# Separate semaphore for the spatial-weight load, and a new slot placement for the x1 squares, the x1 rsqrt and the next block's normalisation

A Trainium2 kernel in raw Bass, reviewed for correctness before it was run.

## The reference

~~~python
import jax, jax.numpy as jnp
from jax import lax
import numpy as np
D_MODEL = 1024
BATCH = 1
SEQ = 2048
DEPTH = 1
MIX_WIDTH = D_MODEL
WIDTH_A = MIX_WIDTH // 2
WIDTH_B = MIX_WIDTH - WIDTH_A
HEADS_A = 4
HEAD_DIM_A = WIDTH_A // HEADS_A
GROUPS_B = 4
CHUNK = 128
CONV_K = 3
PLE_DIM = 256
EPS = 1e-6
SPLITS = [WIDTH_A, WIDTH_A, WIDTH_A, WIDTH_B, WIDTH_B, WIDTH_B, WIDTH_B]
PROJ_WIDTH = sum(SPLITS)
kernel_name = "hybrid_sgu_shortconv_ple_trunk"
def rmsnorm(x, g):
    xf = x.astype(jnp.float32)
    y = xf * lax.rsqrt(jnp.mean(xf * xf, axis=-1, keepdims=True) + EPS)
    return (y * g.astype(jnp.float32)).astype(x.dtype)
def layernorm(x, g, b):
    xf = x.astype(jnp.float32)
    mu = jnp.mean(xf, axis=-1, keepdims=True)
    xc = xf - mu
    var = jnp.mean(xc * xc, axis=-1, keepdims=True)
    y = xc * lax.rsqrt(var + EPS)
    return (y * g.astype(jnp.float32) + b.astype(jnp.float32)).astype(x.dtype)
def spatial_gating(u, v, ln_g, ln_b, w_s, b_s):
    bsz, s_len, _ = v.shape
    n_chunks = s_len // CHUNK
    v = layernorm(v, ln_g, ln_b)
    vh = v.reshape(bsz, n_chunks, CHUNK, HEADS_A, HEAD_DIM_A)
    mask = jnp.tril(jnp.ones((CHUNK, CHUNK), dtype=w_s.dtype))
    ws = w_s * mask[None]
    mixed = jnp.einsum('hts,bnshd->bnthd', ws, vh)
    mixed = mixed + jnp.transpose(b_s)[None, None, :, :, None]
    return u * mixed.reshape(bsz, s_len, WIDTH_A)
def gated_short_conv(h, gate_b, gate_c, conv_w):
    s_len = h.shape[1]
    xc = gate_c * h
    xp = jnp.pad(xc, ((0, 0), (CONV_K - 1, 0), (0, 0)))
    y = xp[:, 0:s_len] * conv_w[:, 0]
    for k in range(1, CONV_K):
        y = y + xp[:, k:k + s_len] * conv_w[:, k]
    return gate_b * y
def setup_inputs(seed: int = 0) -> dict:
    key = jax.random.key(seed)
    ks = jax.random.split(key, 16)
    f32 = jnp.float32
    x = jax.random.normal(ks[0], (BATCH, SEQ, D_MODEL), f32)
    p = jax.random.normal(ks[1], (DEPTH, BATCH, SEQ, PLE_DIM), f32)
    norm_g = 1.0 + 0.02 * jax.random.normal(ks[2], (DEPTH, D_MODEL), f32)
    w_in = jax.random.normal(ks[3], (DEPTH, D_MODEL, PROJ_WIDTH), f32) * D_MODEL ** -0.5
    ln_v_g = 1.0 + 0.02 * jax.random.normal(ks[4], (DEPTH, WIDTH_A), f32)
    ln_v_b = 0.02 * jax.random.normal(ks[5], (DEPTH, WIDTH_A), f32)
    w_s = 0.5 * jax.random.normal(ks[6], (DEPTH, HEADS_A, CHUNK, CHUNK), f32) * CHUNK ** -0.5
    b_s = 1.0 + 0.1 * jax.random.normal(ks[7], (DEPTH, HEADS_A, CHUNK), f32)
    conv_w = jax.random.normal(ks[8], (DEPTH, WIDTH_B, CONV_K), f32) * CONV_K ** -0.5
    w_out = jax.random.normal(ks[9], (DEPTH, MIX_WIDTH, D_MODEL), f32) * MIX_WIDTH ** -0.5
    ple_norm_g = 1.0 + 0.02 * jax.random.normal(ks[10], (DEPTH, D_MODEL), f32)
    w_ple_gate = jax.random.normal(ks[11], (DEPTH, D_MODEL, D_MODEL), f32) * D_MODEL ** -0.5
    w_ple_proj = 0.5 * jax.random.normal(ks[12], (DEPTH, PLE_DIM, D_MODEL), f32) * PLE_DIM ** -0.5
    final_g = 1.0 + 0.02 * jax.random.normal(ks[13], (D_MODEL,), f32)
    return {"x": x, "p": p, "norm_g": norm_g, "w_in": w_in, "ln_v_g": ln_v_g,
            "ln_v_b": ln_v_b, "w_s": w_s, "b_s": b_s, "conv_w": conv_w,
            "w_out": w_out, "ple_norm_g": ple_norm_g, "w_ple_gate": w_ple_gate,
            "w_ple_proj": w_ple_proj, "final_g": final_g}
def reference(x, p, norm_g, w_in, ln_v_g, ln_v_b, w_s, b_s, conv_w, w_out,
              ple_norm_g, w_ple_gate, w_ple_proj, final_g):
    split_idx = list(np.cumsum(SPLITS)[:-1])
    for i in range(DEPTH):
        hn = rmsnorm(x, norm_g[i])
        proj = hn @ w_in[i]
        u_a, v_a, z_a, h_b, gb, gc, z_b = jnp.split(proj, split_idx, axis=-1)
        out_a = spatial_gating(u_a, v_a, ln_v_g[i], ln_v_b[i], w_s[i], b_s[i]) * jax.nn.silu(z_a)
        out_b = gated_short_conv(h_b, gb, gc, conv_w[i]) * jax.nn.silu(z_b)
        x = x + jnp.concatenate([out_a, out_b], axis=-1) @ w_out[i]
        gate = jax.nn.sigmoid(rmsnorm(x, ple_norm_g[i]) @ w_ple_gate[i])
        x = x + gate * (p[i] @ w_ple_proj[i])
    return rmsnorm(x, final_g)
_drawn_inputs = setup_inputs
def setup_inputs(seed=0):
    import zlib
    import numpy as np
    out = dict(_drawn_inputs(seed))
    spreads = {}
    factors = {'norm_g': 3.172,
     'ln_v_g': 64.0,
     'ln_v_b': 64.0,
     'ple_norm_g': 64.0,
     'final_g': 7.519,
     'p': 7.726,
     'b_s': 5.361,
     'w_ple_gate': 8.0,
     'w_ple_proj': 7.731}
    for name, (base, spread) in spreads.items():
        noise = np.random.default_rng([zlib.crc32(name.encode()), seed]).standard_normal(out[name].shape)
        drawn = base * np.exp(spread * noise) if base else spread * noise
        out[name] = __import__('jax').numpy.asarray(drawn.astype(out[name].dtype))
    for name, factor in factors.items():
        out[name] = (out[name] * factor).astype(out[name].dtype)
    return out
~~~

## The kernel before

This version passed the check below.

Parts that the change does not touch are left out, as marked.

~~~python
from contextlib import ExitStack
import concourse.bass as bass
from concourse import mybir
P = 128
HALF = 512
F32 = mybir.dt.float32
F32R = mybir.dt.float32r
I32 = mybir.dt.int32
BF16 = mybir.dt.bfloat16
ALU = mybir.AluOpType
ACT = mybir.ActivationFunctionType
EPS = 1e-6
RSQRT_MAGIC = 0x5F3759DF
NEWTON_ROUNDS = 3
V0, T0, O0, G0, UNITS = 0, 4, 28, 36, 46
Q = 4 * UNITS
PARTS = ("z_a", "u", "h", "gate_c", "gate_b", "z_b")
O_CHUNKS = ((4, 5), (6, 7), (0, 1), (2, 3))
def unit_kind(u):
    if u < T0:
        return "V", 0, u
    if u < O0:
# ... lines 23 to 25 left out
    half, part = divmod(u - G0, 5)
    return ("P", half, 0) if part == 0 else ("G", half, part - 1)
READERS = (["act"] * 4 + ["dve", "dve", "act", "dve", "dve", "dve"] * 4 + ["dve"] * 8 + ["act"] * 16)
ACC_BANKS = 6
ACT_READS = READERS.count("act")
DVE_READS = READERS.count("dve")
def acc_index(u, tile):
# ... lines 33 to 37 left out
    if kind == "O":
        return 28 + 4 * a + tile
    return 36 + 8 * a + (4 if kind == "G" else 0) + tile
def bank_of(n):
    return (n if n < 8 else n + 2) % ACC_BANKS
def unit_of(n):
    return max(u for u in range(UNITS) if n in (acc_index(u, 0), acc_index(u, 3)) or acc_index(u, 0) < n < acc_index(u, 3))
def reads_through(n):
    return READERS[:n + 1].count(READERS[n])
READ_FIRST = (32, 36, 46)
JOBS_AFTER = {
# ... lines 49 to 60 left out
JOBS = sum(len(v) for v in JOBS_AFTER.values())
PRO_JOBS = 10
def jobs_of(last):
    return [(u, job) for u in sorted(JOBS_AFTER) for job in JOBS_AFTER[u] if not (last and job[0] == "xt")]
def build(nc, x, p, norm_g, w_in, ln_v_g, ln_v_b, w_s, b_s, conv_w, w_out, ple_norm_g, w_ple_gate,
# ... lines 66 to 70 left out
    KC = d // P
    TILES = HALF // P
    BLOCKS = seq // HALF
    KP = ple // P
# ... lines 75 to 85 left out
    with ExitStack() as ctx:
        def sb(name, shape, dt):
            return ctx.enter_context(nc.sbuf_tensor(name, shape, dt))
        def sem(name):
            return ctx.enter_context(nc.semaphore(name))
# ... lines 91 to 98 left out
        wst_hi = sb("wst_hi", [P, heads, P], F32R)
        wst_lo = sb("wst_lo", [P, heads, P], F32R)
        w_hi = sb("w_hi", [P, 2, 2 * HALF], F32R)
        w_lo = sb("w_lo", [P, 2, 2 * HALF], F32R)
        ones_r = sb("ones_r", [P, P], F32R)
        w_raw = sb("w_raw", [P, 2, 2 * HALF], F32)
        x_in = sb("x_in", [P, 2, d], F32)
        x_res = sb("x_res", [P, TILES, d], F32)
        norm_b = sb("norm_b", [P, d], F32)
        final_b = sb("final_b", [P, d], F32)
        uz = sb("uz", [P, TILES, HALF], F32)
        v_raw = sb("v_raw", [P, TILES, HALF], F32)
        mix_add = sb("mix_add", [P, heads, P], F32)
        p_nat = sb("p_nat", [P, TILES, ple], F32)
        ident = sb("ident", [P, P], F32)
        xc = sb("xc", [P, HALF + 2], F32)
        xc_tail = sb("xc_tail", [P, heads, 2], F32)
        conv = sb("conv", [P, HALF], F32)
        h_copy = sb("h_copy", [P, HALF], F32)
        gate = sb("gate", [P, 2, HALF], F32)
        branch = sb("branch", [P, 2, HALF], F32)
        square = sb("square", [P, d], BF16)
        ln_g_c = sb("ln_g_c", [P, heads], F32)
        ln_b_c = sb("ln_b_c", [P, heads], F32)
        conv_c = sb("conv_c", [P, heads, 3], F32)
        ple_c = sb("ple_c", [P, KC], F32)
        bn = sb("bn", [P, TILES, 6], F32)
        mean_var = sb("mean_var", [P, TILES, 2], F32)
        sums = sb("sums", [P, 16], F32)
        var = sb("var", [P, 16], F32)
        shifted = sb("shifted", [P, 16], I32)
        rstd = sb("rstd", [P, 16], F32)
        newton = sb("newton", [P, 16], F32)
        warm = sb("warm", [P, 2], F32)
        C_V, C_X, C_X1, C_X2 = 0, 4, 8, 12
        acc = ctx.enter_context(nc.psum_tensor("acc", [P, ACC_BANKS, HALF], F32))
        small = ctx.enter_context(nc.psum_tensor("small", [P, 2, HALF], F32))
        w_landed = [sem("w_landed0"), sem("w_landed1")]
        x_first_landed = [sem(f"x_first_landed{i}") for i in range(TILES)]
        x_in_landed = [sem("x_in_landed0"), sem("x_in_landed1")]
        x_res_landed = sem("x_res_landed")
        p_landed = sem("p_landed")
        norm_landed = sem("norm_landed")
        const_landed = sem("const_landed")
        out_stored = sem("out_stored")
        quarters = sem("quarters")
        mix_done = sem("mix_done")
        xt_done = sem("xt_done")
        pt_done = sem("pt_done")
        x1t_done = sem("x1t_done")
        wst_done = sem("wst_done")
        w_hi_ready = sem("w_hi_ready")
        acc_read_act = sem("acc_read_act")
        sigmoid_ready = sem("sigmoid_ready")
        branch_hi_ready = sem("branch_hi_ready")
        v_hi_ready = sem("v_hi_ready")
        small_hi_ready = sem("small_hi_ready")
        squares_done = sem("squares_done")
        w_lo_ready = sem("w_lo_ready")
        acc_read_dve = sem("acc_read_dve")
        small_read = sem("small_read")
        v_norm_ready = sem("v_norm_ready")
        v_lo_ready = sem("v_lo_ready")
        branch_ready = sem("branch_ready")
        branch_lo_ready = sem("branch_lo_ready")
        xn_ready = sem("xn_ready")
        x2_ready = sem("x2_ready")
        y_ready = sem("y_ready")
        rstd_ready = sem("rstd_ready")
        vec_step = sem("vec_step")
        ident_ready = sem("ident_ready")
        masked = sem("masked")
        pool_set = sem("pool_set")
        VEC_PRO, VEC_BLOCK = 23, 92
        EVENTS_PRO, EVENTS = 2, 5
        block = ctx.enter_context(nc.Block())
        def w_source(u):
            kind, a, part = unit_kind(u % UNITS)
            if kind == "V":
                return w_in_k[:, 2 * part:2 * part + 2, COLUMN0["v"]:COLUMN0["v"] + HALF]
            if kind == "T":
                c = COLUMN0[PARTS[part]] + a * P
                return w_in_k[:, :, c:c + P]
            cols = slice(a * HALF, (a + 1) * HALF)
            if kind == "O":
                k = O_CHUNKS[part][0]
                return w_out_k[:, k:k + 2, cols]
            if kind == "P":
                return w_proj_k[:, :, cols]
            return w_gate_k[:, 2 * part:2 * part + 2, cols]
        def w_view(t, u):
            k = KC if unit_kind(u % UNITS)[0] == "T" else 2
            return t[:, u % 2, :].rearrange("p (k n) -> p k n", k=k)
        def quarter(b, u, tile=3):
            return b * Q + 4 * u + tile + 1
        def event(b, e):
            return b * EVENTS + EVENTS_PRO + e + 1
        def over_blocks(eng, body):
            with eng.Fori(0, BLOCKS - 1) as b:
                body(b, False)
            body(BLOCKS - 1, True)
        @block.sync
        def _(sp):
            def load_w(b, u):
                if not (isinstance(b, int) and b == 0 and u < 2):
                    sp.wait_ge(w_lo_ready, b * UNITS + u - 1)
                sp.dma_start(w_view(w_raw, u), w_source(u)).then_inc(w_landed[u % 2], 16)
            sp.sem_inc(out_stored, 16 * TILES)
            for i in range(TILES):
                sp.dma_start(x_res[:, i, :], x_tiles[0, i]).then_inc(x_first_landed[i], 16)
                if i == 1:
                    sp.dma_start(norm_b[:, :], norm_g[0:1, :].to_broadcast([P, d])).then_inc(norm_landed, 16)
            load_w(0, 0)
            load_w(0, 1)
            sp.dma_start(uz[:, 0, :].rearrange("t (h s) -> t h s", h=heads),
                         w_s[0].rearrange("h t s -> t h s")).then_inc(const_landed, 16)
            sp.dma_start(uz[:, 1, :], b_s.rearrange("l h t -> l (h t)").to_broadcast([P, heads * P])).then_inc(const_landed, 16)
            load_w(0, 2)
            with nc.allow_non_contiguous_dma(reason="a few hundred parameters, once"):
                sp.dma_start(ln_g_c[:, :], ln_v_g[0].rearrange("(h p) -> p h", p=P)).then_inc(const_landed, 16)
                sp.dma_start(ln_b_c[:, :], ln_v_b[0].rearrange("(h p) -> p h", p=P)).then_inc(const_landed, 16)
                sp.dma_start(conv_c[:, :, :], conv_w[0].rearrange("(h p) k -> p h k", p=P)).then_inc(const_landed, 16)
                sp.dma_start(ple_c[:, :], ple_norm_g[0].rearrange("(k p) -> p k", p=P)).then_inc(const_landed, 16)
            load_w(0, 3)
            sp.dma_start(final_b[:, :], final_g.rearrange("(l n) -> l n", l=1).to_broadcast([P, d])).then_inc(const_landed, 16)
            for u in range(4, 8):
                load_w(0, u)
            def body(b, last):
                for u in range(8, UNITS if last else UNITS + 8):
                    load_w(b, u)
                    if u == 12:
                        sp.wait_ge(out_stored, (b + 1) * (16 * TILES))
                        sp.wait_ge(xt_done, b * 8 + 8)
                        sp.dma_start(x_res[:, :, :], x_block[b]).then_inc(x_res_landed, 16)
                        sp.dma_start(p_nat[:, :, :], p_block[b]).then_inc(p_landed, 16)
                    if u == 8 and not last:
                        for i in (0, 1):
                            sp.wait_ge(xt_done, b * 8 + 6 + 2 * i)
                            sp.dma_start(x_in[:, i, :], x_tiles[b + 1, i]).then_inc(x_in_landed[i], 16)
                    if u in (31, 33) and not last:
                        i = 2 if u == 31 else 3
                        sp.wait_ge(xt_done, b * 8 + 8 + 2 * (i - 1))
                        sp.dma_start(x_in[:, i % 2, :], x_tiles[b + 1, i]).then_inc(x_in_landed[i % 2], 16)
                for i in range(TILES):
                    sp.wait_ge(y_ready, b * TILES + i + 1)
                    sp.dma_start(out_tiles[b, i], x_res[:, i, :]).then_inc(out_stored, 16)
            over_blocks(sp, body)
            sp.wait_ge(out_stored, (BLOCKS + 1) * TILES * 16)
        @block.gpsimd
        def _(pool):
            pool.memset(warm[:, 0:1], 0.0).then_inc(pool_set, 1)
            pool.memset(ident[:, :], 0.0).then_inc(pool_set, 1)
            pool.memset(xc_tail[:, :, :], 0.0).then_inc(pool_set, 1)
            pool.wait_ge(pool_set, 3)
            pool.affine_select(out=ident[:, :], in_=ident[:, :], compare_op=ALU.not_equal, fill=1.0, base=0,
                               pattern=[[-1, P]], channel_multiplier=1).then_inc(ident_ready, 1)
            for u in (0, 1):
                pool.wait_ge(w_hi_ready, u + 1)
                pool.tensor_tensor(w_lo[:, u, :], w_raw[:, u, :], w_hi[:, u, :].bitcast(F32),
                                   ALU.subtract).then_inc(w_lo_ready, 1)
            pool.wait_ge(const_landed, 16 * 7)
            wsn = uz[:, 0, :].rearrange("t (h s) -> t h s", h=heads)
            pool.affine_select(out=wsn, in_=wsn, compare_op=ALU.is_ge, fill=0.0, base=0,
                               pattern=[[0, heads], [-1, P]], channel_multiplier=1).then_inc(masked, 1)
        @block.tensor
        def _(pe):
            def product(ps, left_hi, left_lo, right_hi, right_lo, first, last):
                pe.matmul(ps, left_hi, right_hi, start=first, stop=False)
                pe.matmul(ps, left_hi, right_lo, start=False, stop=False)
                return pe.matmul(ps, left_lo, right_hi, start=False, stop=last)
            def wait_bank(b, u, n):
                before = [m for m in range(n) if bank_of(m) == bank_of(n)]
                if before:
                    m = before[-1]
                    if unit_of(m) <= u - 3:
                        return
                    if READERS[m] == "act":
                        pe.wait_ge(acc_read_act, b * ACT_READS + reads_through(m))
                    else:
                        pe.wait_ge(acc_read_dve, b * DVE_READS + reads_through(m))
                    return
                m = max(m for m in range(len(READERS)) if bank_of(m) == bank_of(n))
                if unit_of(m) > UNITS + u - 3 and not (isinstance(b, int) and b == 0):
                    pe.wait_ge(acc_read_act, b * ACT_READS + reads_through(m) - ACT_READS)
            def unit(b, u, tiles=range(TILES)):
                kind, a, part = unit_kind(u)
                pe.wait_ge(w_lo_ready, b * UNITS + u + 1)
                hi, lo = w_view(w_hi, u), w_view(w_lo, u)
                if kind == "T":
                    n = acc_index(u, 0)
                    wait_bank(b, u, n)
                    for k in range(KC):
                        ins = product(acc[:, bank_of(n), :], hi[:, k, :], lo[:, k, :],
                                      hn_hi[:, k, :], hn_lo[:, k, :], k == 0, k == KC - 1)
                        if k % 2:
                            ins.then_inc(quarters, 1)
                    return
                left_hi, left_lo, k0, first, last = {
                    "V": (hn_hi, hn_lo, 2 * part, part == 0, part == 3),
                    "O": (mix_hi, mix_lo, O_CHUNKS[part][0], part == 0, part == 3),
                    "P": (pt_hi, pt_lo, 0, True, True),
                    "G": (x1_hi, x1_lo, 2 * part, part == 0, part == 3),
                }[kind]
                for i in tiles:
                    n = acc_index(u, i)
# ... lines 304 to 338 left out
            def body(b, last):
                index = {job: n for n, (_, job) in enumerate(jobs_of(last))}
                def small_count(job):
                    return b * JOBS + PRO_JOBS + index[job] + 1
                for u in range(1, UNITS if last else UNITS + 1):
                    if u == UNITS:
                        pe.wait_ge(small_read, b * JOBS + PRO_JOBS + JOBS)
# ... lines 346 to 354 left out
                    unit(b, u)
                    for job in JOBS_AFTER.get(u, ()):
                        if job not in index:
                            continue
# ... lines 359 to 373 left out
                        elif what == "pt":
                            pe.wait_ge(p_landed, b * 16 + 16)
                            transposes(n % 2, [p_nat[:, t, i * P:(i + 1) * P] for t in range(TILES)], pt_done)
                        else:
                            pe.wait_ge(acc_read_dve, b * DVE_READS + reads_through(28 + 4 * half + i))
                            transposes(n % 2, [x_res[:, i, (4 * half + k) * P:(4 * half + k + 1) * P]
# ... lines 380 to 382 left out
        def _(act):
            def sigmoid_table():
                act.activation(warm[:, 1:2], warm[:, 0:1], ACT.Sigmoid)
            def split_hi(b, u):
# ... lines 387 to 389 left out
                if unit_kind(u % UNITS)[0] == "G":
                    k = 2 * unit_kind(u)[2]
                    for kk in range(2):
                        ins = act.activation(w_view(w_hi, u)[:, kk, :], w_view(w_raw, u)[:, kk, :], ACT.Copy,
                                             scale=ple_c[:, k + kk:k + kk + 1])
                else:
                    ins = act.activation(w_hi[:, u % 2, :], w_raw[:, u % 2, :], ACT.Copy)
                ins.then_inc(w_hi_ready, 1)
# ... lines 398 to 401 left out
            def x2_squares(b, last, i):
                act.wait_ge(x2_ready, b * 8 + 4 + i + 1)
                squares(x_res[:, i, :], C_X2 + i, b * 12 + 4 + (4 if last else 8) + i)
            def small_hi(bank, target):
                k = target.shape[1]
# ... lines 407 to 426 left out
            PRO_HI, HI_JOBS = 9, JOBS - heads
            def body(b, last):
                jobs = jobs_of(last)
                sigmoid_table()
                for slot in range(4, 50):
                    if slot not in READ_FIRST and (not last or slot + 1 < UNITS):
                        split_hi(b, slot + 1)
                    kind, a, part = unit_kind(slot - 1) if slot <= UNITS else ("end", 0, 0)
                    if slot == 4:
                        for i in range(TILES):
                            act.wait_ge(quarters, quarter(b, 3, i))
                            act.activation(v_raw[:, i, :], acc[:, bank_of(acc_index(3, i)), :], ACT.Copy).then_inc(acc_read_act, 1)
                    if kind == "T":
                        bank = acc[:, bank_of(acc_index(slot - 1, 0)), :]
                        what = PARTS[part]
                        if what in ("z_a", "z_b"):
                            g = 0 if what == "z_a" else 1
                            act.wait_ge(quarters, quarter(b, slot - 1))
                            if a:
                                if g == 0:
                                    act.wait_ge(acc_read_dve, b * DVE_READS + 5 * (a - 1) + 2)
                                else:
                                    act.wait_ge(branch_ready, b * 8 + a)
                            act.activation(gate[:, g, :], bank, ACT.Sigmoid).then_inc(sigmoid_ready, 1)
# ... lines 451 to 458 left out
                        if what == "z_b":
                            act.wait_ge(branch_ready, b * 8 + a + 1)
                            act.activation(mix_hi[:, 4 + a, :], branch[:, a % 2, :], ACT.Copy).then_inc(branch_hi_ready, 1)
                    if kind == "P":
                        for i in range(TILES):
                            act.wait_ge(quarters, quarter(b, slot - 1, i))
                            act.activation((uz, v_raw)[a][:, i, :], acc[:, bank_of(acc_index(slot - 1, i)), :],
                                           ACT.Copy).then_inc(acc_read_act, 1)
                    if kind == "G" and part == 3:
                        if a == 0:
                            act.wait_ge(rstd_ready, event(b, 1 if last else 3))
                        for i in range(TILES):
                            act.wait_ge(quarters, quarter(b, slot - 1, i))
                            if 4 * a + i >= 2:
                                act.wait_ge(x2_ready, b * 8 + 4 * a + i - 1)
                            act.activation(gate[:, i % 2, :], acc[:, bank_of(acc_index(slot - 1, i)), :],
                                           ACT.Sigmoid, scale=rstd[:, C_X1 + i:C_X1 + i + 1]).then_inc(acc_read_act, 1)
                            if last and a and i:
                                x2_squares(b, last, i - 1)
                    if slot in READ_FIRST and (not last or slot + 1 < UNITS):
                        split_hi(b, slot + 1)
                    for n, (u, (what, i, half)) in enumerate(jobs):
                        if u != slot - 1:
                            continue
                        if what == "mix":
                            act.wait_ge(branch_ready, b * 8 + 4 + i + 1)
                            act.activation(mix_hi[:, i, :], branch[:, i % 2, :], ACT.Copy).then_inc(branch_hi_ready, 1)
                        elif what == "xt":
                            act.wait_ge(xt_done, b * 8 + 8 + 2 * i + half + 1)
                            small_hi(n % 2, hn_part(hn_hi, i, half))
                        elif what == "pt":
                            act.wait_ge(pt_done, b * KP + i + 1)
                            small_hi(n % 2, pt_hi[:, i:i + 1, :])
                        else:
                            act.wait_ge(x1t_done, b * 8 + 4 * half + i + 1)
                            small_hi(n % 2, hn_part(x1_hi, i, half))
                    if slot == 10 and not last:
                        for i in (0, 1):
                            act.wait_ge(x_in_landed[i], (b * 2 + 1) * 16)
                            squares(x_in[:, i, :], C_X + i, b * 12 + 4 + i)
                    if slot == 34 and not last:
                        for i in (2, 3):
                            act.wait_ge(x_in_landed[i % 2], (b * 2 + 2) * 16)
                            squares(x_in[:, i % 2, :], C_X + i, b * 12 + 4 + i)
                    if slot == 37:
                        for i in range(TILES):
                            act.wait_ge(acc_read_dve, b * DVE_READS + 25 + i)
                            squares(x_res[:, i, :], C_X1 + i, b * 12 + 4 + (0 if last else 4) + i)
                    if slot == 47:
                        for i in range(TILES - 1 if last else 0, TILES):
                            x2_squares(b, last, i)
            over_blocks(act, body)
        @block.vector
        def _(dve):
            steps = [0]
            def mark(ins):
                steps[0] += 1
                ins.then_inc(vec_step, 1)
            def step(b, ins):
                mark(ins)
                wait_steps(b)
            def wait_steps(b):
                if b is None:
                    dve.wait_ge(vec_step, steps[0])
                else:
                    dve.wait_ge(vec_step, b * VEC_BLOCK + VEC_PRO + steps[0])
            def split_lo(b, u):
                dve.wait_ge(w_hi_ready, b * UNITS + u + 1)
                if unit_kind(u % UNITS)[0] == "G":
                    k = 2 * unit_kind(u)[2]
                    for kk in range(2):
                        ins = dve.scalar_tensor_tensor(
                            out=w_view(w_lo, u)[:, kk, :], in0=w_view(w_raw, u)[:, kk, :],
                            scalar=ple_c[:, k + kk:k + kk + 1], in1=w_view(w_hi, u)[:, kk, :].bitcast(F32),
                            op0=ALU.mult, op1=ALU.subtract)
                else:
                    ins = dve.tensor_tensor(w_lo[:, u % 2, :], w_raw[:, u % 2, :],
                                            w_hi[:, u % 2, :].bitcast(F32), ALU.subtract)
                ins.then_inc(w_lo_ready, 1)
            def small_lo(bank, hi, lo):
                k = lo.shape[1]
                dve.tensor_tensor(lo, small[:, bank, :].rearrange("p (k n) -> p k n", k=k),
                                  hi.bitcast(F32), ALU.subtract).then_inc(small_read, 1)
            def hn_part(t, i, half):
                return t[:, 4 * half:4 * half + 4, i * P:(i + 1) * P]
            def mean_squares(b, c0, c1):
                step(b, dve.tensor_scalar(var[:, c0:c1], sums[:, c0:c1], 1.0 / d, EPS, ALU.mult, ALU.add))
            def rsqrt(b, c0, c1):
                y, v, t = (m[:, c0:c1] for m in (rstd, var, newton))
                step(b, dve.tensor_scalar(shifted[:, c0:c1], v.bitcast(I32), 1, None, ALU.logical_shift_right))
                step(b, dve.tensor_scalar(y.bitcast(I32), shifted[:, c0:c1], -1.0, float(RSQRT_MAGIC),
                                          ALU.mult, ALU.add))
                for r in range(NEWTON_ROUNDS):
                    step(b, dve.scalar_tensor_tensor(out=t, in0=y, scalar=-0.5, in1=y, op0=ALU.mult, op1=ALU.mult))
                    step(b, dve.tensor_tensor(t, t, v, ALU.mult))
                    ins = dve.scalar_tensor_tensor(out=y, in0=t, scalar=1.5, in1=y, op0=ALU.add, op1=ALU.mult)
                    if r < NEWTON_ROUNDS - 1:
                        step(b, ins)
                ins.then_inc(rstd_ready, 1)
            def normalise_x(tile, i):
                dve.scalar_tensor_tensor(out=tile, in0=tile, scalar=rstd[:, C_X + i:C_X + i + 1], in1=norm_b[:, :],
                                         op0=ALU.mult, op1=ALU.mult).then_inc(xn_ready, 1)
            def first_lo(i):
                for half in range(2):
                    dve.wait_ge(small_hi_ready, 2 * i + half + 1)
                    small_lo(half, hn_part(hn_hi, i, half), hn_part(hn_lo, i, half))
            step(None, dve.memset(ones_r[:, :].bitcast(F32), 1.0))
            for pair in range(2):
                c0 = C_X + 2 * pair
                dve.wait_ge(squares_done, 2 * pair + 2)
                mean_squares(None, c0, c0 + 2)
                rsqrt(None, c0, c0 + 2)
                if pair == 0:
                    dve.wait_ge(norm_landed, 16)
                    dve.wait_ge(rstd_ready, 1)
                    normalise_x(x_res[:, 0, :], 0)
                    normalise_x(x_res[:, 1, :], 1)
            dve.wait_ge(rstd_ready, 2)
            first_lo(0)
            normalise_x(x_res[:, 2, :], 2)
            first_lo(1)
            normalise_x(x_res[:, 3, :], 3)
            first_lo(2)
            first_lo(3)
            dve.wait_ge(w_lo_ready, 2)
            dve.wait_ge(small_hi_ready, 9)
            small_lo(0, wst_hi[:, :, :], wst_lo[:, :, :])
            for u in range(2, 5):
                split_lo(0, u)
                if u == 2:
                    dve.wait_ge(wst_done, 2)
                    dve.wait_ge(const_landed, 16 * 7)
                    for h in range(heads):
                        ins = dve.scalar_tensor_tensor(
                            out=mix_add[:, h, :], in0=small[:, 1, h * P:(h + 1) * P], scalar=ln_b_c[:, h:h + 1],
                            in1=uz[:, 1, h * P:(h + 1) * P], op0=ALU.mult, op1=ALU.add)
                    ins.then_inc(small_read, 1)
            assert steps[0] == VEC_PRO
            PRO_HI, HI_JOBS = 9, JOBS - heads
            def body(b, last):
                steps[0] = 0
                jobs = jobs_of(last)
                for slot in range(4, 50):
                    if slot not in READ_FIRST and (not last or slot + 1 < UNITS):
                        split_lo(b, slot + 1)
                    kind, a, part = unit_kind(slot - 1) if slot <= UNITS else ("end", 0, 0)
                    if slot == 4:
                        for i in range(TILES):
                            dve.wait_ge(acc_read_act, b * ACT_READS + i + 1)
                            if i:
                                wait_steps(b)
                            mark(dve.bn_stats(bn[:, i, :], v_raw[:, i, :]))
                            if i:
                                mark(dve.bn_aggr(mean_var[:, i - 1, :], bn[:, i - 1, :]))
                        wait_steps(b)
                        mark(dve.tensor_scalar(var[:, C_V:C_V + 3], mean_var[:, 0:3, 1], EPS, None, ALU.add))
                        mark(dve.bn_aggr(mean_var[:, 3, :], bn[:, 3, :]))
                        wait_steps(b)
                        step(b, dve.tensor_scalar(var[:, C_V + 3:C_V + 4], mean_var[:, 3:4, 1], EPS, None, ALU.add))
                        rsqrt(b, C_V, C_V + 4)
                    if kind == "T":
                        bank = acc[:, bank_of(acc_index(slot - 1, 0)), :]
                        reads = b * DVE_READS + 5 * a
                        what = PARTS[part]
                        dve.wait_ge(quarters, quarter(b, slot - 1)) if what != "h" else None
                        if what == "z_a":
                            dve.wait_ge(sigmoid_ready, b * 8 + 2 * a + 1)
                            dve.tensor_tensor(gate[:, 0, :], bank, gate[:, 0, :], ALU.mult).then_inc(acc_read_dve, 1)
                        if what == "u":
                            dve.wait_ge(acc_read_dve, reads + 1)
                            dve.tensor_tensor(uz[:, a, :], bank, gate[:, 0, :], ALU.mult).then_inc(acc_read_dve, 1)
                            if a == 0:
                                dve.wait_ge(rstd_ready, event(b, 0))
                            dve.tensor_scalar(v_raw[:, a, :], v_raw[:, a, :], mean_var[:, a, 0:1],
                                              rstd[:, C_V + a:C_V + a + 1], ALU.subtract, ALU.mult).then_inc(v_norm_ready, 1)
                            dve.wait_ge(v_norm_ready, b * TILES + a + 1)
# ... lines 635 to 664 left out
                            xh = x_res[:, i, a * HALF:(a + 1) * HALF]
                            dve.tensor_tensor(xh, acc[:, bank_of(acc_index(slot - 1, i)), :], xh, ALU.add).then_inc(acc_read_dve, 1)
                    if kind == "G" and part == 3:
                        for i in range(TILES):
                            dve.wait_ge(acc_read_act, b * ACT_READS + 12 + 8 * a + i + 1)
                            pp = (uz, v_raw)[a][:, i, :]
                            step(b, dve.tensor_tensor(pp, gate[:, i % 2, :], pp, ALU.mult))
                            xh = x_res[:, i, a * HALF:(a + 1) * HALF]
                            dve.tensor_tensor(xh, pp, xh, ALU.add).then_inc(x2_ready, 1)
                    if slot in READ_FIRST and (not last or slot + 1 < UNITS):
                        split_lo(b, slot + 1)
                    hi_jobs = 0
                    for n, (u, (what, i, half)) in enumerate(jobs):
                        if u == slot - 1:
                            if what == "mix":
                                br = branch[:, i % 2, :]
                                dve.wait_ge(mix_done, b * heads + i + 1)
                                dve.scalar_tensor_tensor(
                                    out=br.rearrange("p (c t) -> p c t", c=TILES),
                                    in0=small[:, n % 2, :].rearrange("p (c t) -> p c t", c=TILES),
                                    scalar=ln_g_c[:, i:i + 1],
                                    in1=mix_add[:, i:i + 1, :].to_broadcast([P, TILES, P]),
                                    op0=ALU.mult, op1=ALU.add).then_inc(small_read, 1)
                                dve.wait_ge(small_read, b * JOBS + PRO_JOBS + n + 1)
                                dve.tensor_tensor(br, br, uz[:, i, :], ALU.mult).then_inc(branch_ready, 1)
                                dve.wait_ge(branch_ready, b * 8 + 4 + i + 1)
                                dve.wait_ge(branch_hi_ready, b * 8 + 4 + i + 1)
                                dve.tensor_tensor(mix_lo[:, i, :], br, mix_hi[:, i, :].bitcast(F32),
                                                  ALU.subtract).then_inc(branch_lo_ready, 1)
                            else:
                                dve.wait_ge(small_hi_ready, b * HI_JOBS + PRO_HI + hi_jobs + 1)
                                if what == "pt":
                                    small_lo(n % 2, pt_hi[:, i:i + 1, :], pt_lo[:, i:i + 1, :])
                                else:
                                    th, tl = (hn_hi, hn_lo) if what == "xt" else (x1_hi, x1_lo)
                                    small_lo(n % 2, hn_part(th, i, half), hn_part(tl, i, half))
                        if what != "mix":
                            hi_jobs += 1
                    if not last:
                        if slot in (11, 35):
                            c0 = C_X if slot == 11 else C_X + 2
                            dve.wait_ge(squares_done, b * 12 + 4 + (2 if slot == 11 else 4))
                            mean_squares(b, c0, c0 + 2)
                            rsqrt(b, c0, c0 + 2)
                        for i in {17: (0,), 23: (1,), 40: (2, 3)}.get(slot, ()):
                            if i in (0, 2):
                                dve.wait_ge(rstd_ready, event(b, 1 + i // 2))
                            normalise_x(x_in[:, i % 2, :], i)
                    if slot == 39:
                        dve.wait_ge(squares_done, b * 12 + 4 + (4 if last else 8))
                        mean_squares(b, C_X1, C_X1 + 4)
                        rsqrt(b, C_X1, C_X1 + 4)
                    if slot == 47:
                        dve.wait_ge(squares_done, b * 12 + 4 + (8 if last else 12))
                        mean_squares(b, C_X2, C_X2 + 4)
                        rsqrt(b, C_X2, C_X2 + 4)
                    if slot == 49:
                        dve.wait_ge(rstd_ready, event(b, 2 if last else 4))
                        for i in range(TILES):
                            dve.scalar_tensor_tensor(out=x_res[:, i, :], in0=x_res[:, i, :],
                                                     scalar=rstd[:, C_X2 + i:C_X2 + i + 1], in1=final_b[:, :],
                                                     op0=ALU.mult, op1=ALU.mult).then_inc(y_ready, 1)
                if not last:
                    assert steps[0] == VEC_BLOCK, steps[0]
            over_blocks(dve, body)
_INS = ["x", "p", "norm_g", "w_in", "ln_v_g", "ln_v_b", "w_s", "b_s", "conv_w", "w_out", "ple_norm_g",
        "w_ple_gate", "w_ple_proj", "final_g"]
def kernel(**inputs):
    import numpy as _np
    import concourse.bacc as _bacc
    from concourse import mybir as _mybir
    from concourse.bass_utils import run_bass_kernel_spmd as _run
    nc = _bacc.Bacc("TRN2", target_bir_lowering=False, num_devices=1)
    arrays, args = {}, []
    for name in _INS:
        a = _np.ascontiguousarray(inputs[name])
        arrays[f"in_{name}_dram"] = a
        args.append(nc.dram_tensor(f"in_{name}_dram", a.shape, _mybir.dt.from_np(a.dtype), kind="ExternalInput").ap())
    out = nc.dram_tensor("out_dram", inputs["x"].shape, _mybir.dt.float32, kind="ExternalOutput").ap()
    build(nc, *args, out)
    r = _run(nc, [arrays], core_ids=[0])
    return r.results[0]["out_dram"]
~~~

## The change

The mask of the spatial weights should start as soon as `w_s` has landed, not after every constant, so the `w_s` load gets its own semaphore and the constants' count drops by one load. In the steady block, the four x1 sum-of-squares passes on ScalarE are spread over slots 38 and 39 instead of filling slot 37. VectorE then computes the x1 rsqrt in slot 40, and the normalisation of next-block tiles 2 and 3 is split over slots 39 and 40, so that neither engine has one long burst while weights wait to be split.

~~~diff
--- before.py
+++ after.py
@@ -139,8 +139,9 @@
         x_res_landed = sem("x_res_landed")
         p_landed = sem("p_landed")
         norm_landed = sem("norm_landed")
         const_landed = sem("const_landed")
+        w_s_landed = sem("w_s_landed")
         out_stored = sem("out_stored")
         quarters = sem("quarters")
         mix_done = sem("mix_done")
         xt_done = sem("xt_done")
@@ -210,9 +211,9 @@
                     sp.dma_start(norm_b[:, :], norm_g[0:1, :].to_broadcast([P, d])).then_inc(norm_landed, 16)
             load_w(0, 0)
             load_w(0, 1)
             sp.dma_start(uz[:, 0, :].rearrange("t (h s) -> t h s", h=heads),
-                         w_s[0].rearrange("h t s -> t h s")).then_inc(const_landed, 16)
+                         w_s[0].rearrange("h t s -> t h s")).then_inc(w_s_landed, 16)
             sp.dma_start(uz[:, 1, :], b_s.rearrange("l h t -> l (h t)").to_broadcast([P, heads * P])).then_inc(const_landed, 16)
             load_w(0, 2)
             with nc.allow_non_contiguous_dma(reason="a few hundred parameters, once"):
                 sp.dma_start(ln_g_c[:, :], ln_v_g[0].rearrange("(h p) -> p h", p=P)).then_inc(const_landed, 16)
@@ -255,9 +256,9 @@
             for u in (0, 1):
                 pool.wait_ge(w_hi_ready, u + 1)
                 pool.tensor_tensor(w_lo[:, u, :], w_raw[:, u, :], w_hi[:, u, :].bitcast(F32),
                                    ALU.subtract).then_inc(w_lo_ready, 1)
-            pool.wait_ge(const_landed, 16 * 7)
+            pool.wait_ge(w_s_landed, 16)
             wsn = uz[:, 0, :].rearrange("t (h s) -> t h s", h=heads)
             pool.affine_select(out=wsn, in_=wsn, compare_op=ALU.is_ge, fill=0.0, base=0,
                                pattern=[[0, heads], [-1, P]], channel_multiplier=1).then_inc(masked, 1)
         @block.tensor
@@ -499,10 +500,10 @@
                     if slot == 34 and not last:
                         for i in (2, 3):
                             act.wait_ge(x_in_landed[i % 2], (b * 2 + 2) * 16)
                             squares(x_in[:, i % 2, :], C_X + i, b * 12 + 4 + i)
-                    if slot == 37:
-                        for i in range(TILES):
+                    if slot in (38, 39):
+                        for i in ((0, 1) if slot == 38 else (2, 3)):
                             act.wait_ge(acc_read_dve, b * DVE_READS + 25 + i)
                             squares(x_res[:, i, :], C_X1 + i, b * 12 + 4 + (0 if last else 4) + i)
                     if slot == 47:
                         for i in range(TILES - 1 if last else 0, TILES):
@@ -586,9 +587,9 @@
             for u in range(2, 5):
                 split_lo(0, u)
                 if u == 2:
                     dve.wait_ge(wst_done, 2)
-                    dve.wait_ge(const_landed, 16 * 7)
+                    dve.wait_ge(const_landed, 16 * 6)
                     for h in range(heads):
                         ins = dve.scalar_tensor_tensor(
                             out=mix_add[:, h, :], in0=small[:, 1, h * P:(h + 1) * P], scalar=ln_b_c[:, h:h + 1],
                             in1=uz[:, 1, h * P:(h + 1) * P], op0=ALU.mult, op1=ALU.add)
@@ -705,13 +706,13 @@
                             c0 = C_X if slot == 11 else C_X + 2
                             dve.wait_ge(squares_done, b * 12 + 4 + (2 if slot == 11 else 4))
                             mean_squares(b, c0, c0 + 2)
                             rsqrt(b, c0, c0 + 2)
-                        for i in {17: (0,), 23: (1,), 40: (2, 3)}.get(slot, ()):
+                        for i in {17: (0,), 23: (1,), 39: (2,), 40: (3,)}.get(slot, ()):
                             if i in (0, 2):
                                 dve.wait_ge(rstd_ready, event(b, 1 + i // 2))
                             normalise_x(x_in[:, i % 2, :], i)
-                    if slot == 39:
+                    if slot == 40:
                         dve.wait_ge(squares_done, b * 12 + 4 + (4 if last else 8))
                         mean_squares(b, C_X1, C_X1 + 4)
                         rsqrt(b, C_X1, C_X1 + 4)
                     if slot == 47:
~~~

## The check

The check is the build for the chip, then a run in the instruction-level simulator with its race detector on. The run must end, and the outputs must be finite and agree with the reference within bounds. The ways it can end:

A. it passes
B. a data race: two accesses to the same memory (SBUF, PSUM or DRAM) that nothing orders, a PSUM bank conflict among them
C. a semaphore race: a wait that different increments can meet, or an increment or clear that is not ordered with a wait and can change what the wait sees
D. deadlock or hang: instructions wait on each other for ever, whether the build finds the cycle, the simulator stops, or the run times out
E. NaN or inf turns up in an output or on the way
F. wrong values: finite, but they differ from the reference by more than the check allows
G. a read of memory that was never written or still holds another tile's data, or an access out of bounds
H. the build refuses the kernel: no space, an operand or instruction that the hardware rules do not allow, or a check of the builder such as low-precision accumulation
I. the chip stops the program with an error

## The review, before the run

**Constant semaphores.** `const_landed` used to receive seven DMAs: `w_s`, `b_s`, `ln_g_c`, `ln_b_c`, `conv_c`, `ple_c` and `final_b`. Six remain, and VectorE waits for `16 * 6`, which only all six can meet. `w_s_landed` has one DMA and one wait of 16. No wait in the shown code still asks for 112. A leftover wait in an elided part would hang, but the elided PE and ScalarE prologues have no visible need for one.

**uz in the prologue.** The pool's `affine_select` touches only `uz[:, 0, :]`. The `b_s` DMA, possibly still in flight, writes `uz[:, 1, :]`, which is disjoint. VectorE reads `uz[:, 1, :]` and `ln_b_c` after the 96. VectorE later overwrites `uz[:, 0, :]` after `wst_done` ≥ 2. That wait follows the PE transposes, `masked` and the `w_s` DMA.

**Ordering lost through `masked`.** `masked` formerly implied that all constants had landed. ScalarE reads `ple_c` in `split_hi` from unit 37 on. VectorE's constant wait precedes `split_lo(0, 3)`. PE unit 3 needs `w_lo_ready` ≥ 4, and ScalarE waits on its quarters in slot 4. The chain still covers `ple_c`; VectorE reads `ln_g_c` and `final_b` itself.

**Prologue deadlock.** The last constant, `final_b`, is issued after `load_w(0, 3)`, which needs `w_lo_ready` ≥ 2. The pool supplies both increments before it waits on `w_s_landed`. VectorE's wait therefore needs nothing from VectorE's later work.

**x1 squares.** `acc_read_dve` gains 28 per block: 20 from T and 8 from O. Half 1 of O gives 25..28 in slot 36, so the waits in slots 38 and 39 are met by earlier work. The `squares_done` thresholds keep their order: 4..7 for x, 8..11 for x1, 12..15 for x2, plus 12b. In the last block they are 4..7 for x1 and 8..11 for x2. Slots 38 and 39 come before the first last-block x2 squares in slot 46.

**x_res reused.** VectorE overwrites `x_res` with x2 in slot 41. It waits for `squares_done` of all four x1 passes in slot 40 (12b+12, or 12b+8 in the last block), so the later squares cannot race with that write.

**rstd for the gate.** ScalarE first reads `rstd[:, C_X1+i]` in slot 41 (unit 40, G part 3, half 0), after event 3, or event 1 in the last block. Before block 0 there are 2 events; slots 4, 11, 35 and 40 bring 3, 4, 5 and 6, and `event(0, 3)` is 6. This is the tightest place. In slot 41 ScalarE does `split_hi(42)` before the `rstd` wait. VectorE's slot 40 needs only `w_hi` 41 and the slot 39 squares, so there is no cycle. The x1 rsqrt now has no spare slot, which can cost time but not correctness.

**Normalisation.** Tile 2 in slot 39 waits for event 2, made in slot 35; tile 3 in slot 40 follows on the same engine. The x_in squares (slot 34) were awaited in slot 35, so the in-place write has no reader left. `xn_ready` still counts tiles 0, 1, 2, 3 in order. Tile 2 is merely earlier and tile 3 keeps its slot, so the `xt` jobs cannot newly starve.

**vec_step.** The 11 steps of the x1 rsqrt move from slot 39 to 40 with no other step between. Thresholds and the `VEC_BLOCK` total of 92 hold.

**PSUM.** No reader of `acc` or `small` moves. The shortcut `unit_of(m) <= u - 3` in `wait_bank` depends on those reads, not on the squares.

**Build and numerics.** One more semaphore makes about 42, against the 256 on the core that the Trainium skill's overview page gives, of which some are reserved. Shapes, dtypes and arithmetic are unchanged.

Least trust: the x1 squares → rsqrt → gate chain over slots 38–41, then the elided prologues.

A 0.93, B 0.02, C 0.01, D 0.025, E 0.002, F 0.006, G 0.004, H 0.002, I 0.001

Forecast: A.

## The result

The version passed the check.

## Which parts matter

Each of these was run through the same check:

- the change without its part at lines 214 to 214 (from `w_s[0].rearrange("h t s -> t h s")).then_inc(const_landed, 16)`) of the kernel before: deadlocked ("DeadlockException: Deadlock detected! / simulate(): machine quiescent with 9 timeline(s) still parked — deadlock: /   core 0 I-3399: parked on SemWait { wait: SyncWait { sync_type: semaphore, id: 119, ant_name: Some("wst_done"), wait_mode: sem_ge_imm, wait_value: Some(1), wait_reg: None }, receive_overhead_ns: 8 }")
- the change without its part at lines 259 to 259 (from `pool.wait_ge(const_landed, 16 * 7)`) of the kernel before: deadlocked ("DeadlockException: Deadlock detected! / simulate(): machine quiescent with 9 timeline(s) still parked — deadlock: /   core 0 I-3399: parked on SemWait { wait: SyncWait { sync_type: semaphore, id: 119, ant_name: Some("wst_done"), wait_mode: sem_ge_imm, wait_value: Some(1), wait_reg: None }, receive_overhead_ns: 8 }")
- the change without its part at lines 590 to 590 (from `dve.wait_ge(const_landed, 16 * 7)`) of the kernel before: deadlocked ("DeadlockException: Deadlock detected! / simulate(): machine quiescent with 46 timeline(s) still parked — deadlock: /   core 0 I-4429: parked on SemWait { wait: SyncWait { sync_type: semaphore, id: 111, ant_name: Some("const_landed"), wait_mode: sem_ge_imm, wait_value: Some(112), wait_reg: None }, receive_overhead_ns: 7 }")

## Why

The version passed, so the build, the order of accesses and the values held in that run. The change has two halves: the split of `const_landed`, and the new slots for the x1 work. Only the first was also run with parts left out.

**Split semaphore.** Six DMAs now increment `const_landed`, giving 6 × 16 = 96, and VectorE asks for exactly that: `dve.wait_ge(const_landed, 16 * 6)`. One DMA increments `w_s_landed`, and the pool waits for 16. The three edits must move together, and each omission deadlocked:

- Producer left on the old semaphore. In pool order, `pool.wait_ge(w_s_landed, 16)` stands before the `affine_select` that increments `masked`. Nothing increments `w_s_landed`, so the pool never passes. The tool shows another instruction parked on `wst_done` at 1. The link from `masked` to `wst_done` is in lines left out and is inferred.
- Pool left at `16 * 7` on `const_landed`. Its wait stands at the same place and needs 112, while all increments sum to 96. The tool shows the same parked wait.
- VectorE left at `16 * 7`. The wait follows `split_lo(0, 2)` and precedes `split_lo(0, 3)`. The tool names it: `const_landed`, `wait_value: Some(112)`.

**No cycle through the last constant.** SP issues `final_b` after `load_w(0, 3)`, which waits for `w_lo_ready` of 2. The pool gives both increments before its own wait. Placed after `load_w(0, 5)`, `final_b` would need a count of 4. VectorE would stand at the constants' wait with 3 given, and the two would block each other. Not run.

**Constants that `masked` used to cover.** The pool no longer waits for `ple_c`, which ScalarE reads from `split_hi` of unit 37 on. The chain now runs through VectorE: constants' wait, `split_lo(0, 3)`, PE unit 3 at `w_lo_ready` 4, then ScalarE's `act.wait_ge(quarters, quarter(b, 3, i))`.

**x1 chain.** O half 1 finishes VectorE's 25th to 28th reads of the block in slot 36, and the squares in slots 38 and 39 wait for those counts. VectorE's slot 40 waits for all four squares (12b+12, or 12b+8 in the last block). So the write of x2 into `x_res` in slot 41 comes after them. Event 3, counted 6 in block 0 (2 + slots 4, 11, 35, 40), is what ScalarE awaits in slot 41 before its sigmoids.

One slot later would break this. In slot 41 VectorE's code waits, in the G branch, for `acc_read_act` from those sigmoids, and the rsqrt code stands below it. ScalarE's wait for `rstd_ready` stands before the sigmoids. Each would wait for the other. Not run.

**Normalisation.** Tile 2 in slot 39 waits for the slot 35 event; tile 3 follows on the same engine, so `xn_ready` counts in the same order.

The evidence does not test the slot moves separately, nor show whether the change saves time. The body of `squares` and the PE and ScalarE prologues are among the lines left out.

## On a chip

No chip run is shown, so real timing and any gain in speed stay open. The Trainium skill's page on DMA says only the full count proves that data landed. The 96 is the sum of all six increments, so on that point the code asks for what the page requires.

## The review in hindsight

The forecast of A was right. The deciding steps were the count of six DMAs against `16 * 6`, and the slot trace from the x1 squares to the sigmoids. The review also asked what the old `masked` wait had covered indirectly and found a new chain for `ple_c`, a question easily skipped when a wait is narrowed.

It said that a leftover wait for 112 in an elided part would hang. The runs with the pool's or VectorE's wait, both in shown code, left at `16 * 7` show such a hang. It left the elided prologues open as a risk; the pass closes that for this run.

Its remark that the x1 rsqrt "now has no spare slot" is correct, but it did not work out what one slot later would do. VectorE's slot 41 code, read with ScalarE's, shows a mutual wait there.

## What to carry to other kernels

When one load is taken off a shared semaphore, recount every increment and change the producer and all waiters together: each of the three edits left out here deadlocked. A DMA semaphore proves landing only at its full count, as the Trainium skill's page on DMA states, so a wait for several loads should equal the sum of all increments on that semaphore up to and including theirs, those of loads in flight together with them but not waited for included. When a wait is narrowed, list what it also ordered for others and find the line that orders each of those now.
